# Transformer block: gated attention, pooling, cross-attention, with Strassen-Winograd style products

A Trainium2 kernel in Tile, and a series of changes to it. Each change is traced through the code, then its result is given.

The kernel streams weight pieces ("subs") by DMA into a ring of four `raw` tiles. ScalarE and VectorE split the pieces into float32r high and low parts, mostly in the `wh` and `wl` rings of five, and TensorE multiplies them with split activations into PSUM banks taken by `bank` and returned by `done`. Pairs of column strips (A, B, U, O) run over 16 quads, and the quads that `fast_quads` names for a pair use seven block products instead of eight. Attention heads, pooling and norms are hung on slot numbers by `at` and `first_at`, so they interleave with the weight stream. Long-lived buffers share tags such as `X0` to `X7`, each with one slot, and the framework's dependency tracking and slot hand-over order the engines.

## The inputs

The reference program's inputs, by name, type and shape:

~~~text
x: float32 [1, 256, 4096]
mem: float32 [1, 256, 4096]
g_mix_pre: float32 [1, 4096]
w_in: float32 [1, 4096, 12288]
rel_bias: float32 [1, 16, 192]
w_pool: float32 [1, 4, 512, 512]
pool_scale: float32 [1, 2048]
w_out: float32 [1, 4096, 4096]
g_mix_post: float32 [1, 4096]
g_xa_pre: float32 [1, 4096]
g_mem: float32 [1, 4096]
w_xq: float32 [1, 4096, 1024]
w_xk: float32 [1, 4096, 1024]
w_xv: float32 [1, 4096, 1024]
w_xo: float32 [1, 1024, 4096]
g_xa_post: float32 [1, 4096]
~~~

## The kernel

This version passes the check below. Parts that the changes do not touch are left out, as marked.

~~~python
from contextlib import ExitStack
import numpy as np
import concourse.bass as bass
import concourse.tile as tile
from concourse import mybir
from concourse._compat import with_exitstack
from concourse.masks import make_identity
F32 = mybir.dt.float32
F32R = mybir.dt.float32r
AF = mybir.ActivationFunctionType
OP = mybir.AluOpType
AX = mybir.AxisListType
P = 128
S = 256
D = 4096
KT = D // P
NH = 16
HD = 128
XH = 4
XHD = 256
CHUNK = 64
REL_MAX = 128
EPS = 1e-6
SUB = 1024
WINDOWS = (2, 4, 8, 16)
NEG_INF = -1e30
G_MIX_PRE, G_MIX_POST, G_XA_PRE, G_MEM, G_XA_POST = 0, 32, 64, 96, 128
POOL_SCALE = 160
INV_COUNT = 176
NVEC = INV_COUNT + 4 * 16
XO_HEAD = 6
TAIL = 8
PAIRS = ([p for g in range(4) for p in (("A", g), ("B", g))] + [("U", g) for g in range(4)]
         + [("O", m) for m in range(4)])
DIRECT = (("A", 0), ("O", 0))
FAST = {"in": (2, 4, 6, 8, 10, 12, 14), "out": (2, 4, 6, 8, 10, 12, 14)}
QUADS = KT // 2
POOL_AT = {7: 0, 9: 2}
def stage_of(pair):
    return "first" if pair == ("A", 0) else "out" if pair[0] == "O" else "in"
def fast_quads(pair):
    if pair in DIRECT:
        return ()
    f = FAST[stage_of(pair)]
    if pair == ("B", 0):
        return tuple(c for c in f if c > 7)
    if pair in (("U", 1), ("U", 2), ("U", 3)):
        return tuple(c for c in f if c != 6)
    return f
def plain_late(pair):
    return pair[0] == "O" or pair == ("B", 0)
def strips(pair):
    kind, j = pair
    a, b = {"A": (32, 48), "B": (0, 16), "U": (64, 80), "O": (0, 4)}[kind]
    w = 8 if kind == "O" else 4
    return [[o + w * j + c for c in range(4)] for o in (a, b)]
def plan():
    def cols(kind, c):
        return [[(kind, c, 8 * s + i) for i in range(8)] for s in range(KT // 8)]
    def strip(kind, g, k):
        return [(kind, g, k), (kind, g, k + 1)]
    def pool(g, c):
        return [[("pool", g, c + j, i) for j in range(2) for i in range(4)]]
    subs, meta = [], []
    def put(new):
        subs.extend(new)
        meta.extend([None] * len(new))
    for i, pair in enumerate(PAIRS):
        kind = "out" if pair[0] == "O" else "in"
        n1, n2 = strips(pair)
        for o in range(QUADS):
            if o in POOL_AT and i and PAIRS[i - 1][0] == "U":
                put(pool(PAIRS[i - 1][1], POOL_AT[o]))
            for half in range(2):
                subs.append([(kind, c, 2 * o + half) for c in n1 + n2])
                meta.append((pair, o, half))
    for k in range(0, KT, 2):
        put([[("xk", k)], [("xk", k + 1)], strip("xv", 0, k)])
# ... lines 79 to 89 left out
def stream_order():
    return plan()[0]
@with_exitstack
def block_kernel(ctx: ExitStack, tc: tile.TileContext, x, mem, ws, relb, vecs, out):
# ... lines 94 to 96 left out
    WB = 5
    RAWB = 4
    MB = 6
    const = ctx.enter_context(tc.tile_pool(name="const", bufs=1))
    wpool = ctx.enter_context(tc.tile_pool(name="wpool", bufs=1))
    com = ctx.enter_context(tc.tile_pool(name="com", bufs=1))
    scratch = ctx.enter_context(tc.tile_pool(name="scratch", bufs=1, space=bass.MemoryType.DRAM))
    psum = ctx.enter_context(tc.tile_pool(name="psum", bufs=1, space=bass.MemoryType.PSUM))
# ... lines 105 to 107 left out
    def bank(name):
        tag = free_banks.pop(0)
        t = psum.tile([P, 512], F32, tag=tag, name=name)
        owner[id(t)] = (tag, t)
        return t
    def done(t):
        free_banks.append(owner.pop(id(t))[0])
    def buf(tag, shape, name, dtype=F32, bufs=1):
        return com.tile(shape, dtype, tag=tag, name=name, bufs=bufs)
    tasks, firsts = {}, {}
    def at(i, f, *a):
        tasks.setdefault(i, []).append((f, a))
    def first_at(i, f, *a):
        firsts.setdefault(i, []).append((f, a))
    def pairs(ap):
        return ap.rearrange("p (a b) -> p a b", b=S)
    def tiles(ap):
        return ap.rearrange("p (a b) -> p a b", b=P)
    def tok(t):
        return slice(t * P, t * P + P)
    V, A, T_ = nc.vector, nc.scalar, nc.tensor
    tt = buf("T", [P, 1536], "tt")
    ev = {k: buf(f"e_{k}", [P, 512], f"e_{k}") for k in ("t", "u2", "u3", "c")}
    raws, Hs, Ls = {}, {}, {}
    held = {}
    def load_sub(s, cuts=1):
        if s < n:
            raws[s] = wpool.tile([P, SUB], F32, tag="raw", name="raw", bufs=RAWB)
            w = SUB // cuts
            for j in range(cuts):
                nc.sync.dma_start(raws[s][:, j * w:j * w + w], ws[s][:, j * w:j * w + w])
    def piece(src, cuts=1, to=None):
        w = src.shape[1]
        if to:
            h, l = to()
        else:
            h = wpool.tile([P, SUB], F32R, tag="wh", name="wh", bufs=WB)[:, :w]
            l = wpool.tile([P, SUB], F32R, tag="wl", name="wl", bufs=WB)[:, :w]
        for j in range(cuts):
            c = slice(j * w // cuts, (j + 1) * w // cuts)
            A.copy(h[:, c], src[:, c])
            V.tensor_sub(l[:, c], src[:, c], h[:, c].bitcast(F32))
        return h, l
    def fast(s):
        m = meta[s]
        return m[1] in fast_quads(m[0])
    def split_sub(s, cuts=1):
        Hs[s], Ls[s] = piece(raws.pop(s), cuts, held.get(s))
        load_sub(s + RAWB)
    def quad_sums(s):
        r1, r2 = raws[s], raws[s + 1]
        V.tensor_sub(tt[:, 0:512], r2[:, 512:], r1[:, 512:])
        V.tensor_sub(r1[:, 512:], r1[:, 512:], r1[:, :512])
# ... lines 161 to 170 left out
    def quad_rest(s):
        Hs[s]["t3"] = piece(tt[:, 0:1024])
        Hs[s]["t4"] = piece(tt[:, 1024:1536])
    jobs = {}
    for s in range(n):
        m = meta[s]
        wide = m and m[0] not in DIRECT
        if wide and fast(s):
            if m[2] == 0:
                for j, f in enumerate((quad_sums, quad_split, quad_rest)):
                    jobs.setdefault(s - 3 + j, []).append((f, (s,)))
        else:
            i = s - (2 if wide and m[1] > fast_quads(m[0])[0] else 3)
            jobs.setdefault(i, []).append((split_sub, (s, 1 if s else 2)))
    def split_act(dst, src, g):
        A.activation(dst[0], src, AF.Copy, scale=g)
        V.scalar_tensor_tensor(dst[1], src, g, dst[0].bitcast(F32), op0=OP.mult, op1=OP.subtract)
    def split_copy(h, l, src):
        A.copy(h, src)
        V.tensor_sub(l, src, h.bitcast(F32))
    class Rms:
        def __init__(self, name, acc, sqs, dg, R):
            self.name, self.acc, self.sqs, self.dg, self.R = name, acc, sqs, dg, R
            self.fresh, self.sq, self.i = True, None, 0
        def square(self, src):
            if self.fresh:
                A.activation(pairs(self.acc), src, AF.Square)
                self.fresh = False
            else:
                self.sq = pairs(self.sqs[self.i % 2])[:, :src.shape[1], :]
                self.i += 1
                A.activation(self.sq, src, AF.Square)
        def add(self):
            if self.sq is not None:
                a = pairs(self.acc)
                V.tensor_add(a, a, self.sq)
                self.sq = None
        def sums(self):
            self.p = bank("ms")
            src = pairs(self.acc)
            for t in range(2):
                for j in range(2):
                    T_.matmul(self.p[:, t:t + 1], src[:, j, tok(t)], ones[:, 0:1], start=t + j == 0, stop=j == 1,
                              skip_group_check=True)
        def root(self, src=None):
            v = const.tile([P, 2], F32, name=f"v_{self.name}")
            V.tensor_scalar(v, self.p[:, 0:2] if src is None else src, 1.0 / D, EPS, op0=OP.mult, op1=OP.add)
            if src is None:
                done(self.p)
            self.r = const.tile([P, 2], F32, name=f"r_{self.name}")
            nc.gpsimd.tensor_tensor(out=self.r, in0=v, in1=half, op=OP.pow)
            if self.dg is not None:
                V.tensor_mul(tiles(self.dg), ident[:, None, :].to_broadcast([P, 2, P]),
                             self.r[:, :, None].to_broadcast([P, 2, P]))
        def spread(self):
            self.q = bank("mr")
            T_.matmul(self.q[:, :S], ones, self.dg, start=True, stop=True)
        def keep(self):
            A.copy(self.R, self.q[:, :S])
            done(self.q)
        def all_at(self, i):
            at(i, self.sums)
            first_at(i + 1, self.root)
            if self.dg is not None:
                at(i + 2, self.spread)
                first_at(i + 3, self.keep)
    def mm_cols(acc, H, L, kk, X, first, last):
        w = slice(kk * P, kk * P + P)
        T_.matmul(acc, H[:, w], X, start=first, stop=last, skip_group_check=True)
        T_.matmul(acc[:, :S], L[:, w], X[:, :S], start=False, stop=last, skip_group_check=True)
    def mm_block(acc, xs, w, first, last):
        T_.matmul(acc, xs[0], w[0], start=first, stop=False)
        T_.matmul(acc, xs[1], w[0], start=False, stop=False)
        T_.matmul(acc, xs[0], w[1], start=False, stop=last)
    def mm_tokens(accs, H, L, w, X, first, last):
        for t in range(2):
            mm_block(accs[t], (X[:, tok(t)], X[:, S + t * P:S + t * P + P]), (H[:, w], L[:, w]), first, last)
    def gather(acc, dst, t):
        A.copy(t, acc[:, S:])
        V.tensor_add(dst, acc[:, :S], t)
        done(acc)
    accs = {}
    where = {}
    slot, first_slot, end_slot = {}, {}, {}
    for i, s in enumerate(subs):
        if meta[i]:
            slot[meta[i]] = i
            first_slot.setdefault(meta[i][0], i)
            end_slot[meta[i][0]] = i + 1
            continue
        for t in s:
            where.setdefault(t[:-1], {})[t[-1]] = i
    def begin(*key):
        return min(where[key].values())
    def end(*key):
        return max(where[key].values())
    HOME = {}
    APART = "in", 14
    EXTRA = {(2, "A21"): ("X4", 0), (4, "A21"): ("X4", 1), (6, "A21"): ("X5", 0), (6, "D1"): ("X5", 1),
             (14, "A11"): ("X5", 2)}
    for stage, units, homes in (
            ("in", (6, 7), (("Fb1", (0, 1, 3, 5)), ("Fb2", (7, 9)), ("Fa1", (2, 4, 6, 11, 13)),
                            ("Fa2", (8, 10, 12, 15, 14)))),
            ("out", (4, 8), (("Fb1", (0, 1, 2, 4)), ("Fb2", (3, 5, 7)), ("Fa1", (6, 8, 9, 10, 11)),
                             ("Fa2", (12, 13, 14, 15))))):
        for tag, cs in homes:
            o = 0
            for c in cs:
                HOME[stage, c] = tag, o, units[c in FAST[stage] and (stage, c) != APART]
                o += HOME[stage, c][2]
    for c in range(QUADS):
        HOME["first", c] = f"Fa{1 + c // 8}", 4 * (c % 8), 4
    forms = {tag: buf(tag, [P, 256 * u], tag, dtype=F32R)
             for tag, u in (("Fa1", 33), ("Fa2", 33), ("Fb1", 24), ("Fb2", 12))}
    PLACE = {
        "in": ("A12", "A22", "S4", "S1", "S2", "S3", "A11"),
        "out": ("A11", "A21", "A12", "A22", "S4", "S1", "S2", "S3"),
    }
    extra = {}
    def block(stage, c):
        tag, o, u = HOME[stage, c]
        f = forms[tag][:, 256 * o:256 * (o + u)]
        return tiles(f[:, :u * P]), tiles(f[:, u * P:])
    def unit(pair, c, half, name):
        stage = stage_of(pair)
        h, l = block(stage, c)
        if stage != "first" and c in FAST[stage]:
            if name in ("X1", "X2"):
                name = f"A{name[1]}{half + 1}"
            if name == "D":
                name = ("S3", "D1")[half]
            if stage == "in" and (c, name) in extra:
                return extra[c, name]
            u = PLACE[stage].index(name)
        else:
            u = ("X1", "X2", "D").index(name) + (3 if stage == "in" else 2) * half
        return h[:, u, :], l[:, u, :]
    def sums_of(a11, a21, a12, a22, dst):
        V.tensor_add(dst[:, 1, :], a21, a22)
        V.tensor_sub(dst[:, 2, :], dst[:, 1, :], a11)
        V.tensor_sub(dst[:, 3, :], a11, a21)
        V.tensor_sub(dst[:, 0, :], a12, dst[:, 2, :])
    def products(pair, o, half):
        if pair in DIRECT:
            return (("c11", "X1", 0), ("c21", "X2", 0), ("c12", "X1", 1), ("c22", "X2", 1))
        if o in fast_quads(pair):
            if half == 0:
                return (("P2", "A12", ("b2", 0)), ("P3", "S4", ("b2", 1)), ("P1", "A11", ("b1", 0)),
                        ("P5", "S1", ("b1", 1)))
            return ("P7", "S3", ("t3", 0)), ("P6", "S2", ("t3", 1)), ("P4", "A22", ("t4", 0))
        if plain_late(pair):
            return ("P2", "X1", 0), ("P4", "X2", 0), ("P3", "X1", 1), ("Q", "X2", 1)
        return ("P2", "X1", 0), ("P4", "X2", 0), ("P3", "D", 1), ("P5", "X2", 1)
    left = {}
    for pair in PAIRS:
        for o in range(QUADS):
            for half in range(2):
                for k, _, _ in products(pair, o, half):
                    left[pair, k] = left.get((pair, k), 0) + 1
    open_banks = {}
    def mm_pair(i):
        pair, o, half = meta[i]
        if fast(i):
            w = Hs.pop(i - 1) if half else Hs[i]
        else:
            w = Hs.pop(i), Ls.pop(i)
        for k, xname, wn in products(pair, o, half):
            key = pair, k
            start = key not in open_banks
            if start:
                open_banks[key] = bank(k)
            left[key] -= 1
            if fast(i):
# ... lines 344 to 347 left out
            c = slice(512 * wn, 512 * wn + 512)
            mm_block(open_banks[key], unit(pair, o, half, xname), (h[:, c], l[:, c]), start, left[key] == 0)
    def take(pair, k):
        assert left[pair, k] == 0
        b = open_banks.pop((pair, k))
        done(b)
        return b
    def result(pair):
        names = ("t", "u3", "u2", "c") if plain_late(pair) else ("t", "c", "u2", "u3")
        return dict(zip(("c11", "c21", "c12", "c22"), (ev[k] for k in names)))
    def early(pair):
        t, u2, u3, c = ev["t"], ev["u2"], ev["u3"], ev["c"]
        A.copy(t, take(pair, "P1"))
        V.tensor_add(u2, t, take(pair, "P6"))
        V.tensor_add(u3, u2, take(pair, "P7"))
        if plain_late(pair):
            p5 = take(pair, "P5")
            V.tensor_add(u2, u2, p5)
            V.tensor_add(c, u3, p5)
    def late1(pair):
        r, t, u2, u3, c = result(pair), ev["t"], ev["u2"], ev["u3"], ev["c"]
        if pair in DIRECT:
            for j, k in enumerate(("c11", "c21")):
                A.activation(r[k], take(pair, k), AF.Copy, scale=rx.r[:, j:j + 1] if pair == ("A", 0) else 1.0)
            return
        V.tensor_add(t, t, take(pair, "P2"))
        V.tensor_add(r["c21"], u3, take(pair, "P4"))
    def late2(pair):
        r, t, u2, u3, c = result(pair), ev["t"], ev["u2"], ev["u3"], ev["c"]
        if pair in DIRECT:
            for j, k in enumerate(("c12", "c22")):
                A.activation(r[k], take(pair, k), AF.Copy, scale=rx.r[:, j:j + 1] if pair == ("A", 0) else 1.0)
        elif plain_late(pair):
# ... lines 381 to 387 left out
    def turn(pair, k, dst, scale=1.0):
        src, p = result(pair)[k], bank("tn")
        for c in range(4):
            T_.transpose(p[:, c * P:(c + 1) * P], src[:, c * P:(c + 1) * P], ident)
        if scale == 1.0:
            A.copy(dst, tiles(p))
        else:
            A.activation(dst, tiles(p), AF.Copy, scale=scale)
        done(p)
    def gate(pair, k):
        g, th = result(pair)[k], hd["x7"][:, 512:]
        A.activation(th, g, AF.Tanh, scale=0.5)
        V.scalar_tensor_tensor(g, th, 1.0, g, op0=OP.add, op1=OP.mult)
    for pair in PAIRS:
        if pair not in DIRECT:
            at(slot[pair, fast_quads(pair)[-1], 1] + 1, early, pair)
        e = end_slot[pair]
        at(e, late1, pair)
        at(e + 1, late2, pair)
    xch = {}
    hd = {"x7": buf("X7", [P, 1024], "x7"), "x6": buf("X6", [P, 1024], "x6")}
    rx = Rms("x", ev["t"], (ev["u2"], ev["u3"]), hd["x7"][:, 0:256], hd["x7"][:, 256:512])
    def load_x(c, key, eng=None):
        xch[key, c] = pairs(tt[:, 512 * (c % 3):512 * (c % 3) + 512])
        (eng or nc.sync).dma_start(xch[key, c], x[c])
    def x_prep(c):
        h, l = block("first", c)
        for j in range(2):
            k = 2 * c + j
            split_act((h[:, 2 * j:2 * j + 2, :], l[:, 2 * j:2 * j + 2, :]), tiles(xch[0, c][:, j, :]),
                      gv[:, G_MIX_PRE + k:G_MIX_PRE + k + 1])
    def x_stat(c):
        rx.square(xch.pop((0, c)))
        rx.add()
    rx.all_at(KT // 2 - 1)
    def x_forms(c):
        src = xch.pop((1, c))
        ft = tiles(hd["ft"][c % 2])
        R = tiles(rx.R)
        spots = ((6, 8), (0, 2)) if c in FAST["in"] else ((0, 2), (3, 5))
        for j in range(2):
            k = 2 * c + j
            a, b = spots[j]
            V.scalar_tensor_tensor(ft[:, a:b, :], tiles(src[:, j, :]), gv[:, G_MIX_PRE + k:G_MIX_PRE + k + 1], R,
                                   op0=OP.mult, op1=OP.mult)
        if c in FAST["in"]:
            sums_of(ft[:, 6, :], ft[:, 7, :], ft[:, 0, :], ft[:, 1, :], ft[:, 2:6, :])
        else:
            q = ft[:, :6, :].rearrange("p (k f) b -> p k f b", f=3)
            V.tensor_sub(q[:, :, 2, :], q[:, :, 0, :], q[:, :, 1, :])
    def x_split(c):
        ft = tiles(hd["ft"][c % 2])
        h, l = block("in", c)
        split_copy(h, l, ft[:, :h.shape[1], :])
        for k, (name, u) in enumerate((("A21", 7), ("A11", 6), ("D1", 2))):
            if (c, name) in EXTRA:
                tag, o = EXTRA[c, name]
                e = hd[tag][:, 256 * o:256 * o + 256]
                extra[c, name] = e[:, :P], e[:, P:]
                if name == "D1":
                    V.tensor_sub(ft[:, u, :], ft[:, 0, :], ft[:, 1, :])
                split_copy(*extra[c, name], ft[:, u, :])
    def x_buffers():
        hd["ft"] = [buf(tag, [P, 1024], "ft") for tag in ("X2", "X3")]
        for tag in ("X4", "X5"):
            hd[tag] = buf(tag, [P, 1024], f"extra{tag[1]}", dtype=F32R)
    first = KT // 2 + 3
    at(first - 3, x_buffers)
    for c in range(QUADS):
        i = first + (3 * c) // 2
        at(i - 3, load_x, c, 1)
        first_at(i, x_forms, c)
    for c in range(QUADS):
        first_at(first + (3 * c) // 2 + 1, x_split, c)
    def a_gates(hg):
        gate(("A", hg), "c12")
        gate(("A", hg), "c22")
    def a_keep(hg):
        r = result(("A", hg))
        if hg == 0:
            hd["v"] = buf("X0", [P, 1024], "v")[:, :512], hd["x6"][:, :512]
            hd["sg"] = buf("X1", [P, 4, S], "sg")
        for t in range(2):
            A.copy(hd["v"][t], r[f"c{t + 1}1"])
    def a_turn(hg, t):
        turn(("A", hg), ("c12", "c22")[t], hd["sg"][:, :, tok(t)], 0.5)
    def b_turn(hg, j):
        if hg == 0:
            hd["qk"[j]] = buf(("X2", "X3")[j], [P, 4, S], "qk"[j])
        for t in range(2):
            turn(("B", hg), f"c{t + 1}{j + 1}", hd["qk"[j]][:, :, tok(t)])
    def head_bias(h):
        nc.sync.dma_start(hd["x6"][:, 512:896], relb[h])
    def head_scores(h):
        p, q, k = bank("sc"), hd["q"][:, h % 4, :], hd["k"][:, h % 4, :]
        T_.matmul(p[:, 0:P], q[:, 0:P], k[:, 0:P], start=True, stop=False, skip_group_check=True)
        T_.matmul(p[:, P:384], q[:, P:], k, start=False, stop=True, skip_group_check=True)
        hd["s", h] = p
    parts = (slice(0, P), slice(P, 384))
    def head_max(h):
        e, p = hd["x7"][:, :384], hd.pop(("s", h))
        V.scalar_tensor_tensor(e, p[:, :384], HD ** -0.5, hd["x6"][:, 512:896], op0=OP.mult, op1=OP.add)
        done(p)
        st = buf("st", [P, 8], "st", bufs=2)
        for t, c in enumerate(parts):
            V.reduce_max(st[:, t:t + 1], e[:, c], axis=AX.X)
        V.tensor_scalar(st[:, 2:4], st[:, 0:2], -1.0, None, op0=OP.mult)
        hd["p", h] = e, st
    def head_exp(h):
        e, st = hd["p", h]
        for t, c in enumerate(parts):
            A.activation(e[:, c], e[:, c], AF.Exp, bias=st[:, 2 + t:3 + t], accum_out=st[:, 4 + t:5 + t])
    def head_soft(h):
        e, st = hd.pop(("p", h))
        V.reciprocal(st[:, 6:8], st[:, 4:6])
        for t, c in enumerate(parts):
            A.activation(e[:, c], e[:, c], AF.Copy, scale=st[:, 6 + t:7 + t])
        hd["p", h] = e
    def head_turn(h):
        p, e = bank("pt"), hd.pop(("p", h))
        for j in range(3):
            T_.transpose(p[:, j * P:(j + 1) * P], e[:, j * P:(j + 1) * P], ident)
        hd["pt", h] = p
    def head_turned(h):
        p = hd.pop(("pt", h))
        if h == 0:
            hd["t"] = buf("X4", [P, 1024], "ptc")[:, :384]
        A.copy(hd["t"], p[:, :384])
        done(p)
    def head_att(h):
        p, v, t = bank("at"), hd["v"], hd["t"]
        c = slice((h % 4) * P, (h % 4) * P + P)
        T_.matmul(p[:, :S], v[0][:, c], t[:, :S], start=True, stop=False, skip_group_check=True)
        T_.matmul(p[:, P:S], v[1][:, c], t[:, S:], start=False, stop=True, skip_group_check=True)
        hd["at", h] = p
    yd = scratch.tile([QUADS, P, 2, S], F32, name="yd")
    def head_y(h):
        p = hd.pop(("at", h))
        y = hd["sg"][:, h % 4, :]
        V.tensor_mul(y, p[:, :S], y)
        done(p)
    def y_store(kt, src, j):
        nc.sync.dma_start(yd[kt // 2][:, kt % 2, :], hd[src][:, j, :])
    for hg in range(4):
        e = end_slot["A", hg]
        at(e + (3 if hg else 11), a_gates, hg)
        at(e + (6 if hg else 13), a_keep, hg)
        for t in range(2):
            at(e + (10 if hg else 13) + 2 * t, a_turn, hg, t)
        e = end_slot["B", hg]
        at(e + 2, b_turn, hg, 0)
        at(e + 3, b_turn, hg, 1)
        for j in range(4):
            h, o = 4 * hg + j, e + 6 + 7 * j
            at(o - 3, head_bias, h)
            at(o, head_scores, h)
            first_at(o + 1, head_max, h)
            at(o + 2, head_exp, h)
            first_at(o + 3, head_soft, h)
            at(o + 5, head_turn, h)
            first_at(o + 6, head_turned, h)
            at(o + 9, head_att, h)
            at(o + 10, head_y, h)
            at(o + 12, y_store, h, "sg", j)
    pg = {}
    def pool_u(g):
        if g == 0:
            for k, tag in (("u", "X2"), ("w", "X3")):
                pg[k] = buf(tag, [P, 4, S + 16], k)
                V.memset(pg[k][:, :, 0:16], 0.0)
            pg["d"] = [None, None]
        for t in range(2):
            turn(("U", g), f"c{t + 1}1", pg["u"][:, :, 16 + t * P:16 + t * P + P])
    def pool_sum(g, b, j):
        step, o = 1 << j, 2 * (1 - j % 2)
        src = pg["w"][:, o:o + 2, :] if j else pg["u"][:, 2 * b:2 * b + 2, :]
        o = 2 * (j % 2)
        V.tensor_add(pg["w"][:, o:o + 2, 16:], src[:, :, 16:], src[:, :, 16 - step:S + 16 - step])
    def pool_d(g, b):
        u = pg["u"][:, 2 * b:2 * b + 2, :]
        o = 2 * (g % 2)
        w = pg["w"][:, o:o + 2, :]
        f = buf("f", [P, 2, 16], "f")
        ic = gv[:, INV_COUNT + 16 * g:INV_COUNT + 16 * g + 16][:, None, :].to_broadcast([P, 2, 16])
        V.tensor_mul(f, w[:, :, 16:32], ic)
        d = w[:, :, 16:]
        V.scalar_tensor_tensor(d, d, 1.0 / WINDOWS[g], u[:, :, 16:], op0=OP.mult, op1=OP.subtract)
        V.tensor_sub(d[:, :, 0:16], f, u[:, :, 16:32])
        if g == 0 or b and g == 3:
            pg["d"][b] = buf("X5" if g else ("X4", "X0")[b], [P, 2, 512], f"d{b}", dtype=F32R)
        hl = pg["d"][b]
        A.copy(hl[:, :, :S], d)
    def pool_rest(g, b):
        hl, o = pg["d"][b], 2 * (g % 2)
        V.tensor_sub(hl[:, :, S:], pg["w"][:, o:o + 2, 16:], hl[:, :, :S].bitcast(F32))
    def pool_turn(g, t):
        turn(("U", g), ("c12", "c22")[t], hd["sg"][:, :, tok(t)], 0.5)
    def pool_y(g, c):
        p = accs.pop(("pool", g, c))
        for j in range(2):
            y = hd["sg"][:, c + j, :]
            k = POOL_SCALE + 4 * g + c + j
            V.scalar_tensor_tensor(y, p[:, j * S:j * S + S], gv[:, k:k + 1], y, op0=OP.mult, op1=OP.mult)
        done(p)
    for g in range(4):
        e = end_slot["U", g]
        at(e + 2, pool_u, g)
        for b in range(2):
# ... lines 596 to 607 left out
    def load_y(c):
        if c < 4 and c % 2 == 0:
            hd["yin", c // 2] = buf(("X0", "X6")[c // 2], [P, 2, 2, S], "yin")
        ych[c] = hd["yin", c % 4 // 2][:, c % 2, :, :]
        nc.sync.dma_start(ych[c], yd[c])
    def y_sums(c):
        u = ych[c].rearrange("p a (t b) -> p (a t) b", b=P)
        ych[c] = [u]
        if c in FAST["out"]:
            t = tiles(tt[:, 512 * (c // 2 % 2):512 * (c // 2 % 2) + 512])
            sums_of(u[:, 0, :], u[:, 1, :], u[:, 2, :], u[:, 3, :], t)
            ych[c].append(t)
    def y_round(c):
        for j, t in enumerate(ych[c]):
            A.copy(block("out", c)[0][:, 4 * j:4 * j + 4, :], t)
    def y_rest(c):
        h, l = block("out", c)
        for j, t in enumerate(ych.pop(c)):
            V.tensor_sub(l[:, 4 * j:4 * j + 4, :], t, h[:, 4 * j:4 * j + 4, :].bitcast(F32))
    for c in range(QUADS):
# ... lines 628 to 633 left out
    ssq = const.tile([P, 2, 8], F32, name="ssq")
    def x2(k, m=1):
        return x2t[k // 4][:, k % 4:k % 4 + m, :]
    def o_turn(m, s):
        if m == 0 and s == 0:
            x2t.extend(buf(f"X{j}", [P, 4, S], f"x2_{j}") for j in range(8))
        for t in range(2):
            turn(("O", m), f"c{t + 1}{s + 1}", x2t[2 * m + s][:, :, tok(t)])
    def o_sq(m, s):
        for t in range(2):
            b = result(("O", m))[f"c{t + 1}{s + 1}"]
            A.activation(b, b, AF.Square, accum_out=ssq[:, t, 2 * m + s:2 * m + s + 1])
# ... lines 646 to 650 left out
    e_out = end_slot["O", 3] - 1
    ry = Rms("y", None, None, tt[:, 768:1024], ev["c"][:, 0:256])
    def y_root():
        s = const.tile([P, 2], F32, name="s_y")
        V.reduce_sum(s, ssq, axis=AX.X)
        ry.root(s)
# ... lines 657 to 660 left out
    def late_buffers():
        lc = late["lc"] = buf("Fb1", [P, 6144], "lc")
        late["k"] = [pairs(lc[:, 1024 * j:1024 * j + 1024]) for j in range(2)]
        late["v"] = [pairs(lc[:, 2048 + 1024 * j:2048 + 1024 * j + 1024]) for j in range(2)]
        late["qe"] = pairs(lc[:, 4096:5120]).rearrange("p (a b) c -> p a (b c)", b=2)
        late["xt"] = [lc[:, 5120 + 512 * j:5120 + 512 * j + 512] for j in range(2)]
        rm.acc, rm.sqs = lc[:, 3072:3584], (lc[:, 3584:4096], lc[:, 4096:4608])
        late["m"] = buf("Fb2", [P, MB, 512], "mhl", dtype=F32R)
    mch, mHL = {}, {}
    rm = Rms("m", None, None, None, None)
    count = [0]
    def load_m(c, j):
        if j and c % 4 > 1:
            mch[c] = pairs(ev[("u2", "u3")[c % 2]])
        else:
            mch[c] = late["v"][j][:, 2 * (c % 2):2 * (c % 2) + 2, :]
        nc.sync.dma_start(mch[c], mem[c])
    def m_prep(kt, stat):
        mHL[kt] = late["m"][:, count[0] % MB, :]
        count[0] += 1
        split_act((mHL[kt][:, :S], mHL[kt][:, S:]), mch[kt // 2][:, kt % 2, :], gv[:, G_MEM + kt:G_MEM + kt + 1])
        if kt % 2:
            c = mch.pop(kt // 2)
            if stat:
                rm.square(c)
    def m_pass(slots, home, stat=False):
        for kt, i, j in slots:
            if kt % 2 == 0:
                at(j, load_m, kt // 2, home)
            at(i, m_prep, kt, stat)
            if stat and kt % 2:
                at(i + 1, rm.add)
    uses = sorted(where["xk",].items())
    at(uses[0][1] - 8, late_buffers)
    m_pass([(k, i - 3, i - 6) for k, i in uses], 0, True)
    rm.all_at(uses[-1][1])
    m_pass([(k, i - 2, i - 6) for k, i in sorted(where["xv", 1].items())], 1)
    kv = {}
    def xk_keep(j):
        a = accs["xk",][j]
        kv["kt"] = late["xt"][j % 2]
        A.activation(kv["kt"], a, AF.Copy, scale=rm.r[:, j // 2:j // 2 + 1])
        done(a)
    def xk_turn(j):
        t, s = divmod(j, 2)
        p = bank("kp")
        for c in range(4):
            T_.transpose(p[:, c * P:(c + 1) * P], kv["kt"][:, c * P:(c + 1) * P], ident)
        A.copy(late["k"][s][:, :, tok(t)], tiles(p))
        done(p)
    def xv_keep(s):
        for t, a in enumerate(accs.pop(("xv", s))):
            A.activation(late["v"][s][:, 2 * t:2 * t + 2, :], pairs(a), AF.Copy, scale=rm.r[:, t:t + 1])
            done(a)
# ... lines 715 to 721 left out
    def h2HL(k):
        return h2[k // 16][:, k % 16, :]
    def load_x2(c):
        t = late["k"][c // 2 % 2]
        for j in range(2):
            x2c[c + j] = t[:, 2 * j:2 * j + 2, :]
            nc.sync.dma_start(x2c[c + j], x[c + j])
    def x2_sum(c):
        if c == 0:
            for j in range(2):
                h2[j] = buf(f"Fa{j + 1}", [P, 16, 512], "h2HL", dtype=F32R)
        for k in (2 * c, 2 * c + 1):
            V.scalar_tensor_tensor(x2(k)[:, 0, :], x2(k)[:, 0, :], gv[:, G_MIX_POST + k:G_MIX_POST + k + 1], ry.R,
                                   op0=OP.mult, op1=OP.mult)
        V.tensor_add(x2(2 * c, 2), x2(2 * c, 2), x2c.pop(c))
    def x2_split(c):
        r2.square(x2(2 * c, 2))
        for k in (2 * c, 2 * c + 1):
            split_act((h2HL(k)[:, :S], h2HL(k)[:, S:]), x2(k)[:, 0, :], gv[:, G_XA_PRE + k:G_XA_PRE + k + 1])
        r2.add()
# ... lines 742 to 751 left out
    def scaled(key, dst, R):
        s = tt[:, 512:768]
        gather(accs.pop(key), s, tt[:, 0:256])
        V.tensor_mul(dst, s, R.R)
    def xq_keep(c):
        scaled(("xq", c), late["qe"][:, 0, (c % 2) * S:(c % 2) * S + S], r2)
    sc = XHD ** -0.5
    def xa_scores(h):
        p, q, k = bank("xs"), pairs(late["qe"][:, 0, :]), late["k"][h // 2]
        for i in range(2):
            for j in range(2):
                T_.matmul(p[:, i * S:(i + 1) * S], q[:, j, i * P:(i + 1) * P], k[:, 2 * (h % 2) + j, :],
                          start=j == 0, stop=j == 1)
        xa["s", h] = p
    def xa_max(h):
        xa["st"] = buf("st", [P, 8], "xst", bufs=2)
        V.reduce_max(xa["st"][:, 0:2], pairs(xa["s", h]), axis=AX.X)
        V.tensor_scalar(xa["st"][:, 2:4], xa["st"][:, 0:2], -sc, None, op0=OP.mult)
    def xa_exp(h):
        p, e, st = xa.pop(("s", h)), pairs(late["qe"][:, 1, :]), xa["st"]
        for i in range(2):
            A.activation(e[:, i, :], p[:, i * S:(i + 1) * S], AF.Exp, bias=st[:, 2 + i:3 + i], scale=sc,
                         accum_out=st[:, 4 + i:5 + i])
        done(p)
        xa["e", h] = e, st
    def xa_soft(h):
        e, st = xa.pop(("e", h))
        V.reciprocal(st[:, 6:8], st[:, 4:6])
        for i in range(2):
            V.tensor_scalar(e[:, i, :], e[:, i, :], st[:, 6 + i:7 + i], None, op0=OP.mult)
        xa["p", h] = e
    def xa_turn(h):
        p, e = bank("xt"), xa.pop(("p", h))
        for j in range(2):
            for i in range(2):
                T_.transpose(p[:, j * S + i * P:j * S + (i + 1) * P], e[:, i, j * P:(j + 1) * P], ident)
        xa["pt", h] = p
    def xa_turned(h):
        t, p = pairs(late["xt"][h % 2]), xa.pop(("pt", h))
        A.copy(t, pairs(p))
        done(p)
        xa["pt", h] = t
    def xa_att(h):
        p, t = bank("xat"), xa.pop(("pt", h))
        for d in range(2):
            for j in range(2):
                v = late["v"][h // 2][:, 2 * j + h % 2, d * P:(d + 1) * P]
                T_.matmul(p[:, d * S:(d + 1) * S], v, t[:, j, :], start=j == 0, stop=j == 1)
        xa["at", h] = p
    def xa_out(h):
        if h == 0:
            xa["o"] = buf("Fa2", [P, 16, 512], "xoHL", dtype=F32R)
        a = xa.pop(("at", h))
        p, o = pairs(a), xa["o"][:, 2 * h:2 * h + 2, :]
        A.copy(o[:, :, :S], p)
        V.tensor_sub(o[:, :, S:], p, o[:, :, :S].bitcast(F32))
        done(a)
# ... lines 809 to 833 left out
    def xo_keep(c):
        if c == 0:
            y2["y"] = buf("Fa1", [P, KT, S], "y2")
        gather(accs.pop(("xo", c)), y2["y"][:, c, :], tt[:, 256 * (c % 2):256 * (c % 2) + 256])
    def xo_sq(c):
        rz.square(y2["y"][:, c:c + 2, :])
    def xo_add(c):
        rz.add()
        for k in (c, c + 1):
            V.tensor_scalar(y2["y"][:, k, :], y2["y"][:, k, :], gv[:, G_XA_POST + k:G_XA_POST + k + 1], None,
                            op0=OP.mult)
# ... lines 845 to 851 left out
    def hold_upper(j):
        r = xa["o"][:, 8 + 4 * j:12 + 4 * j, :].rearrange("p a b -> p (a b)")
        return r[:, :SUB], r[:, SUB:]
    def hold_forms():
        r = buf("Fb2", [P, 2, SUB], "wtail", dtype=F32R)
        return r[:, 0, :], r[:, 1, :]
# ... lines 858 to 861 left out
    zs = const.tile([P, 2, 2], F32, name="zs")
    def tail_base():
        rz.sums()
        z["base"] = const.tile([P, 2], F32, name="z_base")
        V.tensor_scalar(z["base"], rz.p[:, 0:2], 1.0 / D, EPS, op0=OP.mult, op1=OP.add)
        done(rz.p)
    def tail_stat(t, j):
        A.activation(ev["u2"], accs["xo", j, t] if t and j else ev["tc"[j]], AF.Square, accum_out=zs[:, t, j:j + 1])
        b = z["b"] = z["base"][:, t:t + 1] if j == 0 else z["b"]
        v = const.tile([P, 1], F32, name=f"v_z{t}{j}")
        V.tensor_scalar(v, zs[:, t, j:j + 1], 1.0 / D, b, op0=OP.mult, op1=OP.add)
        z["b"] = v
    def tail_root(t):
        r = z["r", t] = const.tile([P, 1], F32, name=f"r_z{t}")
        nc.gpsimd.tensor_tensor(out=r, in0=z["b"], in1=half[:, 0:1], op=OP.pow)
        V.tensor_scalar(tt[:, 768:896], ident, r[:, 0:1], None, op0=OP.mult)
    def tail_spread(t):
        z["q", t] = bank("mr")
        T_.matmul(z["q", t][:, :P], ones, tt[:, 768:896], start=True, stop=True)
    def tail_copy(t, j):
        a = accs.pop(("xo", j, t))
        A.copy(ev["tc"[j]], a)
        done(a)
    def tail_turn(t, j):
        p = z["p", j] = bank("tn")
        for c in range(4):
            T_.transpose(p[:, c * P:(c + 1) * P], ev["tc"[j]][:, c * P:(c + 1) * P], ident)
    def tail_gain(t, j):
        p = z.pop(("p", j))
        for c in range(4):
            k = first_tail + 4 * j + c
            V.tensor_scalar(y2["y"][:, k, tok(t)], p[:, c * P:(c + 1) * P], gv[:, G_XA_POST + k:G_XA_POST + k + 1],
                            None, op0=OP.mult)
        done(p)
    def tail_scale(t, a, b):
        y = y2["y"][:, a:b, tok(t)]
        V.tensor_mul(y, y, z["q", t][:, :P][:, None, :].to_broadcast([P, b - a, P]))
        if b == (first_tail if t else KT):
            done(z["q", t])
    def tail_out(t, eng, a, b):
        y = y2["y"][:, a:b, tok(t)]
        eng.tensor_add(y, y, x2(a, b - a)[:, :, tok(t)])
        (nc.scalar if t and eng is nc.gpsimd else nc.sync).dma_start(out[:, a:b, tok(t)], y)
    def tail_last(j):
        a, e = accs.pop(("xo", j, 1), None), ev["tc"[j]]
        A.activation(e, e if a is None else a, AF.Copy, scale=z["r", 1])
        if a is not None:
            done(a)
    def tail_end(j):
        p = z.pop(("p", j))
        a = first_tail + 4 * j
        for c in range(4):
            V.scalar_tensor_tensor(y2["y"][:, a + c, tok(1)], p[:, c * P:(c + 1) * P],
                                   gv[:, G_XA_POST + a + c:G_XA_POST + a + c + 1], x2(a + c)[:, 0, tok(1)],
                                   op0=OP.mult, op1=OP.add)
        done(p)
        nc.sync.dma_start(out[:, a:a + 4, tok(1)], y2["y"][:, a:a + 4, tok(1)])
# ... lines 919 to 964 left out
    def mm_pool(key, H, L, kk, kt):
        c = key[2]
        if c % 2 == 0 and kt == 0:
            accs[key] = bank("pool")
        acc = accs["pool", key[1], c - c % 2][:, S * (c % 2):S * (c % 2) + S]
        X, w = pg["d"][kt // 2][:, kt % 2, :], slice(kk * P, kk * P + P)
        for j, (a, b) in enumerate(((H, X[:, :S]), (H, X[:, S:]), (L, X[:, :S]))):
            T_.matmul(acc, a[:, w], b, start=kt + j == 0, stop=kt == 3 and j == 2, skip_group_check=True)
    def mm(i):
# ... lines 974 to 977 left out
        H, L = Hs.pop(i), Ls.pop(i)
        for kk, t in enumerate(subs[i]):
# ... lines 980 to 991 left out
            else:
                if kind == "xq":
                    X = h2HL(kt)
                else:
                    X = xa["o"][:, kt, :]
                mm_cols(accs[key], H, L, kk, X, first, last)
    gv = const.tile([P, NVEC], F32, name="gv")
# ... lines 999 to 1005 left out
    ident = const.tile([P, P], F32, name="ident")
    make_identity(nc, ident)
    ones = const.tile([P, P], F32, name="ones")
    V.memset(ones, 1.0)
    half = const.tile([P, 2], F32, name="half")
    V.memset(half, -0.5)
    A.activation(const.tile([P, 2], F32, name="warm"), half, AF.Exp)
# ... lines 1013 to 1036 left out
    def cols(a):
        return np.ascontiguousarray(a.reshape(a.shape[0] // P, P, -1))
# ... lines 1039 to 1062 left out
def bias_tiles(rel_bias):
    def tile_of(q0, nk):
        q, k = q0 + np.arange(P)[:, None], np.arange(nk)[None, :]
        b = rel_bias[0][:, np.clip(q - k, -(CHUNK - 1), REL_MAX) + CHUNK - 1]
        return np.where((k // CHUNK <= q // CHUNK)[None], b, np.float32(NEG_INF))
    return np.ascontiguousarray(np.concatenate([tile_of(0, P), tile_of(P, S)], axis=2).astype(np.float32))
def kernel(**inputs):
# ... lines 1070 to 1072 left out
    def tokens(a):
        t = a[0].T.reshape(KT // 2, 2, P, S)
        return np.ascontiguousarray(t.transpose(0, 2, 1, 3))
# ... lines 1076 to 1090 left out
    args = [nc.dram_tensor(k, a.shape, mybir.dt.from_np(a.dtype), kind="ExternalInput").ap() for k, a in arrays.items()]
    args.append(nc.dram_tensor("out_dram", (P, KT, S), F32, kind="ExternalOutput").ap())
# ... lines 1093 to 1098 left out
~~~

## The check

Each version is built for the chip and then run in the instruction-level simulator with its race detector on. The run must end, and the outputs must be finite and agree with the reference within bounds. A version can fail by a data race (a PSUM bank conflict among them), a semaphore race, a deadlock, NaN or inf, wrong values, a read of memory that it has not written, or a refusal by the build. The simulator fills memory that was never written with NaN and refuses most reads of bytes that still belong to an earlier tile. Tile gives a tile its slot at its first write; tiles of one tag take their slots in the order in which the code first writes them, while other ready work may be reordered; a deadlock over slots is found when the kernel is built.

## Change 1, to the kernel above

This one passes the check and is taken as given; a later change starts from it.

~~~diff
--- before.py
+++ after.py
@@ -42,11 +42,7 @@
     if pair in DIRECT:
         return ()
     f = FAST[stage_of(pair)]
-    if pair == ("B", 0):
-        return tuple(c for c in f if c > 7)
-    if pair in (("U", 1), ("U", 2), ("U", 3)):
-        return tuple(c for c in f if c != 6)
-    return f
+    return tuple(c for c in f if c > 7) if pair == ("B", 0) else f
 def plain_late(pair):
     return pair[0] == "O" or pair == ("B", 0)
 def strips(pair):
@@ -297,9 +293,7 @@
         if stage != "first" and c in FAST[stage]:
             if name in ("X1", "X2"):
                 name = f"A{name[1]}{half + 1}"
-            if name == "D":
-                name = ("S3", "D1")[half]
-            if stage == "in" and (c, name) in extra:
+            if stage == "in" and (name == "A21" or name == "A11" and (stage, c) == APART):
                 return extra[c, name]
             u = PLACE[stage].index(name)
         else:
@@ -439,18 +433,19 @@
         ft = tiles(hd["ft"][c % 2])
         h, l = block("in", c)
         split_copy(h, l, ft[:, :h.shape[1], :])
-        for k, (name, u) in enumerate((("A21", 7), ("A11", 6), ("D1", 2))):
-            if (c, name) in EXTRA:
-                tag, o = EXTRA[c, name]
-                e = hd[tag][:, 256 * o:256 * o + 256]
-                extra[c, name] = e[:, :P], e[:, P:]
-                if name == "D1":
-                    V.tensor_sub(ft[:, u, :], ft[:, 0, :], ft[:, 1, :])
-                split_copy(*extra[c, name], ft[:, u, :])
+        if ("in", c) == APART:
+            e = hd["x5"][:, 0, 256:512]
+            extra[c, "A11"] = e[:, :P], e[:, P:]
+            split_copy(*extra[c, "A11"], ft[:, 6, :])
+        if c in FAST["in"] and c not in fast_quads(("B", 0)):
+            j = FAST["in"].index(c)
+            e = hd["extra"][:, 256 * j:256 * j + 256]
+            extra[c, "A21"] = e[:, :P], e[:, P:]
+            split_copy(*extra[c, "A21"], ft[:, 7, :])
     def x_buffers():
         hd["ft"] = [buf(tag, [P, 1024], "ft") for tag in ("X2", "X3")]
-        for tag in ("X4", "X5"):
-            hd[tag] = buf(tag, [P, 1024], f"extra{tag[1]}", dtype=F32R)
+        hd["extra"] = buf("X4", [P, 1024], "extra", dtype=F32R)
+        hd["x5"] = buf("X5", [P, 2, 512], "x5", dtype=F32R)
     first = KT // 2 + 3
     at(first - 3, x_buffers)
     for c in range(QUADS):
@@ -465,10 +460,11 @@
     def a_keep(hg):
         r = result(("A", hg))
         if hg == 0:
-            hd["v"] = buf("X0", [P, 1024], "v")[:, :512], hd["x6"][:, :512]
+            vs = buf("X0", [P, 1024], "vs", dtype=F32R)
+            hd["vs"] = vs[:, :512], vs[:, 512:]
             hd["sg"] = buf("X1", [P, 4, S], "sg")
-        for t in range(2):
-            A.copy(hd["v"][t], r[f"c{t + 1}1"])
+        split_copy(*hd["vs"], r["c11"])
+        A.copy(hd["x6"][:, :512], r["c21"])
     def a_turn(hg, t):
         turn(("A", hg), ("c12", "c22")[t], hd["sg"][:, :, tok(t)], 0.5)
     def b_turn(hg, j):
@@ -478,10 +474,22 @@
             turn(("B", hg), f"c{t + 1}{j + 1}", hd["qk"[j]][:, :, tok(t)])
     def head_bias(h):
         nc.sync.dma_start(hd["x6"][:, 512:896], relb[h])
+    def head_qk_split(h):
+        if "hl" not in hd:
+            hd["hl"] = buf("X4", [P, 2, 512], "ahl", dtype=F32R)
+            hd["ql"] = hd["x5"][:, 0, :256]
+        d, q = hd["hl"], hd["ql"]
+        split_copy(d[:, 0, :S], d[:, 0, S:], hd["k"][:, h % 4, :])
+        split_copy(q[:, :P], q[:, P:], hd["q"][:, h % 4, P:])
+    def mm3(o, w, wl, x, xl, start, stop):
+        T_.matmul(o, w, x, start=start, stop=False, skip_group_check=True)
+        T_.matmul(o, w, xl, start=False, stop=False, skip_group_check=True)
+        T_.matmul(o, wl, x, start=False, stop=stop, skip_group_check=True)
     def head_scores(h):
-        p, q, k = bank("sc"), hd["q"][:, h % 4, :], hd["k"][:, h % 4, :]
-        T_.matmul(p[:, 0:P], q[:, 0:P], k[:, 0:P], start=True, stop=False, skip_group_check=True)
-        T_.matmul(p[:, P:384], q[:, P:], k, start=False, stop=True, skip_group_check=True)
+        p, d, q = bank("sc"), hd["hl"], hd["ql"]
+        T_.matmul(p[:, 0:P], hd["q"][:, h % 4, 0:P], hd["k"][:, h % 4, 0:P], start=True, stop=False,
+                  skip_group_check=True)
+        mm3(p[:, P:384], q[:, :P], q[:, P:], d[:, 0, :S], d[:, 0, S:], False, True)
         hd["s", h] = p
     parts = (slice(0, P), slice(P, 384))
     def head_max(h):
@@ -510,15 +518,15 @@
         hd["pt", h] = p
     def head_turned(h):
         p = hd.pop(("pt", h))
-        if h == 0:
-            hd["t"] = buf("X4", [P, 1024], "ptc")[:, :384]
-        A.copy(hd["t"], p[:, :384])
+        A.copy(hd["x7"][:, 128:512], p[:, :384])
         done(p)
+    def head_pt_split(h):
+        split_copy(hd["hl"][:, 1, :S], hd["hl"][:, 1, S:], hd["x7"][:, 128:384])
     def head_att(h):
-        p, v, t = bank("at"), hd["v"], hd["t"]
+        p, vs, d = bank("at"), hd["vs"], hd["hl"]
         c = slice((h % 4) * P, (h % 4) * P + P)
-        T_.matmul(p[:, :S], v[0][:, c], t[:, :S], start=True, stop=False, skip_group_check=True)
-        T_.matmul(p[:, P:S], v[1][:, c], t[:, S:], start=False, stop=True, skip_group_check=True)
+        mm3(p[:, :S], vs[0][:, c], vs[1][:, c], d[:, 1, :S], d[:, 1, S:], True, False)
+        T_.matmul(p[:, P:S], hd["x6"][:, c], hd["x7"][:, 384:512], start=False, stop=True, skip_group_check=True)
         hd["at", h] = p
     yd = scratch.tile([QUADS, P, 2, S], F32, name="yd")
     def head_y(h):
@@ -540,12 +548,14 @@
         for j in range(4):
             h, o = 4 * hg + j, e + 6 + 7 * j
             at(o - 3, head_bias, h)
+            at(o - 2, head_qk_split, h)
             at(o, head_scores, h)
             first_at(o + 1, head_max, h)
             at(o + 2, head_exp, h)
             first_at(o + 3, head_soft, h)
             at(o + 5, head_turn, h)
             first_at(o + 6, head_turned, h)
+            at(o + 6, head_pt_split, h)
             at(o + 9, head_att, h)
             at(o + 10, head_y, h)
             at(o + 12, y_store, h, "sg", j)
@@ -555,7 +565,7 @@
             for k, tag in (("u", "X2"), ("w", "X3")):
                 pg[k] = buf(tag, [P, 4, S + 16], k)
                 V.memset(pg[k][:, :, 0:16], 0.0)
-            pg["d"] = [None, None]
+            pg["d"] = [hd["hl"], None]
         for t in range(2):
             turn(("U", g), f"c{t + 1}1", pg["u"][:, :, 16 + t * P:16 + t * P + P])
     def pool_sum(g, b, j):
@@ -573,8 +583,8 @@
         d = w[:, :, 16:]
         V.scalar_tensor_tensor(d, d, 1.0 / WINDOWS[g], u[:, :, 16:], op0=OP.mult, op1=OP.subtract)
         V.tensor_sub(d[:, :, 0:16], f, u[:, :, 16:32])
-        if g == 0 or b and g == 3:
-            pg["d"][b] = buf("X5" if g else ("X4", "X0")[b], [P, 2, 512], f"d{b}", dtype=F32R)
+        if b and g in (0, 3):
+            pg["d"][1] = buf("X5" if g else "X0", [P, 2, 512], "d1", dtype=F32R)
         hl = pg["d"][b]
         A.copy(hl[:, :, :S], d)
     def pool_rest(g, b):
~~~

## Change 2, on top of change 1

This one passes the check and is taken as given; a later change starts from it.

~~~diff
--- before.py
+++ after.py
@@ -262,8 +262,6 @@
         return max(where[key].values())
     HOME = {}
     APART = "in", 14
-    EXTRA = {(2, "A21"): ("X4", 0), (4, "A21"): ("X4", 1), (6, "A21"): ("X5", 0), (6, "D1"): ("X5", 1),
-             (14, "A11"): ("X5", 2)}
     for stage, units, homes in (
             ("in", (6, 7), (("Fb1", (0, 1, 3, 5)), ("Fb2", (7, 9)), ("Fa1", (2, 4, 6, 11, 13)),
                             ("Fa2", (8, 10, 12, 15, 14)))),
~~~

## Change 3, to the kernel above

~~~diff
--- before.py
+++ after.py
@@ -299,7 +299,7 @@
                 name = f"A{name[1]}{half + 1}"
             if name == "D":
                 name = ("S3", "D1")[half]
-            if stage == "in" and (c, name) in extra:
+            if (c, name) in extra:
                 return extra[c, name]
             u = PLACE[stage].index(name)
         else:
@@ -450,7 +450,7 @@
     def x_buffers():
         hd["ft"] = [buf(tag, [P, 1024], "ft") for tag in ("X2", "X3")]
         for tag in ("X4", "X5"):
-            hd[tag] = buf(tag, [P, 1024], f"extra{tag[1]}", dtype=F32R)
+            hd[tag] = buf(tag, [P, 1024], "extra", dtype=F32R)
     first = KT // 2 + 3
     at(first - 3, x_buffers)
     for c in range(QUADS):
@@ -511,7 +511,7 @@
     def head_turned(h):
         p = hd.pop(("pt", h))
         if h == 0:
-            hd["t"] = buf("X4", [P, 1024], "ptc")[:, :384]
+            hd["t"] = buf("X4", [P, 384], "ptc")
         A.copy(hd["t"], p[:, :384])
         done(p)
     def head_att(h):
~~~

The change lets `unit` consult `extra` at the "out" stage too, gives both `x_buffers` float32r tiles the name `extra`, and shrinks `ptc` to 384 columns. Two things are to be checked: whether every "out" lookup in `unit` returns a view of `block("out", c)`, and whether `ptc` at 384 columns covers all that `head_turned` writes and `head_att` reads while sharing tag `X4`.

("O", 0) is in `DIRECT`, so its quads ask for "X1" and "X2". Quads 2 and 4 are in `FAST["out"]`, so at half 0 "X2" becomes "A21". `x_split` stored (2, "A21") and (4, "A21") as views of the `X4` tile `extra`. Without the stage test `unit` returns those views, not `block("out", c)`, and `extra` gains readers at slots 394 and 398.

At 384 columns `ptc` covers the copy in `head_turned` and both reads, `t[:, :S]` and `t[:, S:]`. Its slot is the trouble: `X4` has one. `head_turned` of head 0, at slot 76, must wait until quads 2 and 4 of ("O", 0) have read `extra`. Quad 2 adds to bank `c21` after quad 0 does. Quad 0 reads `block("out", 0)`, filled from `yd[0]`, which `y_store` writes for heads 0 and 1 after `head_att`. That function reads `ptc`, so the circle is closed.

The stuck copy also leaves the bank `pt` full, so its tag's next tile waits. The wrong operand in the "out" products is a second fault, but the build stops first.

Verdict: it deadlocks.

Result: the version deadlocked.

~~~text
DeadlockException: Deadlock detected!
Tile ptc_1919 (needed by I-1920, InstTensorCopy from kernel.py::515) is waiting for a slot of tag 'X4' of pool 'com' (bufs=1); all of that tag's slots are held by extra_559.
Tile raw_1925 (needed by I-1926, InstDMACopy from kernel.py::138) is waiting for a slot of tag 'raw' (without tag= or offset=, a tile's tag is its name) of pool 'wpool' (bufs=4); all of that tag's slots are held by raw_1832, raw_1855, raw_1878, raw_1880.
Tile sc_1947 (needed by I-1948, InstMatmult from kernel.py::483) is waiting for a slot of tag 'b6' of pool 'psum' (bufs=1); all of that tag's slots are held by pt_1903.
If the tiles on a line above must be live at the same time, raise bufs= for their tag or give some of them another tag.
  line 1093, in kernel: with tile.TileContext(nc) as tc:
~~~

## Change 4, to the kernel above

~~~diff
--- before.py
+++ after.py
@@ -299,7 +299,7 @@
                 name = f"A{name[1]}{half + 1}"
             if name == "D":
                 name = ("S3", "D1")[half]
-            if stage == "in" and (c, name) in extra:
+            if (c, name) in extra:
                 return extra[c, name]
             u = PLACE[stage].index(name)
         else:
~~~

The change removes the test for the "in" stage from the lookup in `extra` inside `unit`. Two things are to be checked: whether no quad and name requested by an `O` pair is a key of `extra`, and whether the `X4` and `X5` tiles of `x_buffers` still own their slots at every read of a view that the lookup returns.

`x_split` makes five keys: (2, "A21") and (4, "A21") on `X4`, and (6, "A21"), (6, "D1") and (14, "A11") on `X5`. ("O", 0) is in `DIRECT` and has no fast quads, so `unit` renames its "X1" and "X2" at half 0 to "A11" and "A21" for every quad in `FAST["out"]`. Quads 2, 4, 6 and 14 therefore hit keys, and the first place fails.

The `X4` tile now has readers at slots 394 and 398 and keeps its single slot until then. `ptc` wants that slot at 76, when `head_turned` copies the bank `pt` of head 0. The late readers in turn need `ptc`. Their products into `c21` follow quad 0's product in the same bank, and quad 0 reads `block("out", 0)`. `y_round` fills that from `yd[0]`, `y_store` wrote `yd[0]` from `head_y`, and `head_y` needs `head_att` of head 0, which reads `hd["t"]`.

So `ptc` waits for `X4`, `X4` for ("O", 0), and ("O", 0) for `ptc`. Bank `pt` stays held as well. The input forms in "out" products would also give wrong sums, but the build never gets past the circle.

Verdict: it deadlocks.

Result: the version deadlocked.

~~~text
DeadlockException: Deadlock detected!
Tile ptc_1919 (needed by I-1920, InstTensorCopy from kernel.py::515) is waiting for a slot of tag 'X4' of pool 'com' (bufs=1); all of that tag's slots are held by extra4_559.
Tile raw_1925 (needed by I-1926, InstDMACopy from kernel.py::138) is waiting for a slot of tag 'raw' (without tag= or offset=, a tile's tag is its name) of pool 'wpool' (bufs=4); all of that tag's slots are held by raw_1832, raw_1855, raw_1878, raw_1880.
Tile sc_1947 (needed by I-1948, InstMatmult from kernel.py::483) is waiting for a slot of tag 'b6' of pool 'psum' (bufs=1); all of that tag's slots are held by pt_1903.
If the tiles on a line above must be live at the same time, raise bufs= for their tag or give some of them another tag.
  line 1093, in kernel: with tile.TileContext(nc) as tc:
~~~

## Change 5, to the kernel above

~~~diff
--- before.py
+++ after.py
@@ -44,7 +44,7 @@
     f = FAST[stage_of(pair)]
     if pair == ("B", 0):
         return tuple(c for c in f if c > 7)
-    if pair in (("U", 1), ("U", 2), ("U", 3)):
+    if pair in ():
         return tuple(c for c in f if c != 6)
     return f
 def plain_late(pair):
@@ -450,7 +450,7 @@
     def x_buffers():
         hd["ft"] = [buf(tag, [P, 1024], "ft") for tag in ("X2", "X3")]
         for tag in ("X4", "X5"):
-            hd[tag] = buf(tag, [P, 1024], f"extra{tag[1]}", dtype=F32R)
+            hd[tag] = buf(tag, [P, 1024], "extra", dtype=F32R)
     first = KT // 2 + 3
     at(first - 3, x_buffers)
     for c in range(QUADS):
@@ -465,7 +465,7 @@
     def a_keep(hg):
         r = result(("A", hg))
         if hg == 0:
-            hd["v"] = buf("X0", [P, 1024], "v")[:, :512], hd["x6"][:, :512]
+            hd["v"] = buf("X0", [P, 512], "v"), hd["x6"][:, :512]
             hd["sg"] = buf("X1", [P, 4, S], "sg")
         for t in range(2):
             A.copy(hd["v"][t], r[f"c{t + 1}1"])
@@ -511,7 +511,7 @@
     def head_turned(h):
         p = hd.pop(("pt", h))
         if h == 0:
-            hd["t"] = buf("X4", [P, 1024], "ptc")[:, :384]
+            hd["t"] = buf("X4", [P, 384], "ptc")
         A.copy(hd["t"], p[:, :384])
         done(p)
     def head_att(h):
~~~

The change empties the list of pairs that skip fast quad 6, renames the extra tiles, and narrows `v` and `ptc` to the columns used. Two things are to be checked: whether the `wh`, `wl` and `raw` slots suffice when a fast quad 6 precedes the pool subs in a `U` pair, and whether the narrowed `X0` and `X4` tiles cover every access through `hd["v"]` and `hd["t"]`.

In ("U", 1), which starts at 288, quad 5 is subs 298 and 299, quad 6 is 300 and 301, the pool sub is 302 and quad 7 is 303 and 304. `jobs` splits 298 and 299 at slots 296 and 297, runs quad 6's three steps at 297 to 299, and splits 302 at 299. A fast quad makes four pieces: b1, b2, t3 and t4.

With `WB = 5` each piece takes the slot of the fifth before it. b1, b2 and t3 take quad 4's, read at 296 and 297. t4 takes 298's, read at 298, and the pool piece 299's, read at 299. 303 and 304, split at 301 and 302, take b1's and b2's, read at 300. None waits for a matmul of a later slot, and ("U", 2) and ("U", 3) are laid out alike. After `split_sub(299)` raw tiles 300 to 303 fill the four `raw` slots exactly.

`A.copy(hd["v"][t], ...)` writes 512 columns and `head_att` slices at most up to 512. `hd["t"]` is written over 384 columns and read as 0:256 and 256:384. The tiles named `extra` keep separate tags.

Verdict: it passes the check.

Result: the version passed the check.

## Change 6, to the kernel above

~~~diff
--- before.py
+++ after.py
@@ -42,11 +42,7 @@
     if pair in DIRECT:
         return ()
     f = FAST[stage_of(pair)]
-    if pair == ("B", 0):
-        return tuple(c for c in f if c > 7)
-    if pair in (("U", 1), ("U", 2), ("U", 3)):
-        return tuple(c for c in f if c != 6)
-    return f
+    return tuple(c for c in f if c > 7) if pair == ("B", 0) else f
 def plain_late(pair):
     return pair[0] == "O" or pair == ("B", 0)
 def strips(pair):
~~~

The change makes quad 6 fast for `U` pairs 1 to 3, as it already is for `U` pair 0, by simplifying `fast_quads`. Two things are to be checked: whether every unit that `products` names for quad 6 has a filled place in `block` or `extra`, and whether the `wh`, `wl` and `raw` slots suffice for the fast quad beside the pool subs placed at quad 7.

A fast quad asks `unit` for A12, S4, A11, S1, S3, S2 and A22. `PLACE["in"]` lists all seven, and `HOME["in", 6]` has 7 units. `x_forms(6)` puts A11 and A21 in `ft` 6 and 7, A12 and A22 in 0 and 1, and `sums_of` fills 2 to 5 with S4, S1, S2 and S3. `x_split(6)`, at slot 29, copies `ft` 0 to 6 into the block in `PLACE` order. The keys of `extra` for quad 6 are A21 and D1, so every lookup goes to a filled unit.

Take ("U", 2), from 322: quad 6 is 334 and 335, the pool sub 336, quad 7 337 and 338, quad 8 339 and 340. The quad's pieces b1 and b2 come at 332, t3 and t4 at 333, the pool piece at 333. With five slots, t4 follows sub 332, read at 332, and the pool piece follows sub 333, read at 333. Quad 8's b1 and b2, at 337, follow t3 and t4, read at 335. Its t3, at 338, follows the pool piece, read at 336. `split_sub(336)` loads raw 340 at slot 333, ahead of `quad_sums` at 336. ("U", 1) and ("U", 3) are laid out alike, so the slots suffice.

Verdict: it passes the check.

Result: the version passed the check.

## Change 7, on top of change 2

~~~diff
--- before.py
+++ after.py
@@ -563,7 +563,7 @@
             for k, tag in (("u", "X2"), ("w", "X3")):
                 pg[k] = buf(tag, [P, 4, S + 16], k)
                 V.memset(pg[k][:, :, 0:16], 0.0)
-            pg["d"] = [hd["hl"], None]
+            pg["d"] = [None, None]
         for t in range(2):
             turn(("U", g), f"c{t + 1}1", pg["u"][:, :, 16 + t * P:16 + t * P + P])
     def pool_sum(g, b, j):
@@ -581,8 +581,8 @@
         d = w[:, :, 16:]
         V.scalar_tensor_tensor(d, d, 1.0 / WINDOWS[g], u[:, :, 16:], op0=OP.mult, op1=OP.subtract)
         V.tensor_sub(d[:, :, 0:16], f, u[:, :, 16:32])
-        if b and g in (0, 3):
-            pg["d"][1] = buf("X5" if g else "X0", [P, 2, 512], "d1", dtype=F32R)
+        if g == 0 or b and g == 3:
+            pg["d"][b] = buf("X5" if g else ("X4", "X0")[b], [P, 2, 512], f"d{b}", dtype=F32R)
         hl = pg["d"][b]
         A.copy(hl[:, :, :S], d)
     def pool_rest(g, b):
~~~

The change gives `pool_d` its own tile `d0` on tag `X4` in place of the shared `hl`, allocated at `g == 0` together with `d1` on `X0`. Two things are to be checked: whether the last head's reads of `hl` in `head_att` come before the first write of `d0`, and whether `pg["d"]` holds the right tile at every use in `pool_rest` and `mm_pool`.

Head 15 has o = 256 + 6 + 21 = 283. `head_pt_split` runs at 289 and `head_att`, the last reader of `hl`, at 292. `d0` is a new tile on `X4`, which has one slot, so its first write, `A.copy(hl[:, :, :S], d)` in `pool_d(0, 0)`, waits until every access of `ahl` is done. `head_att` does not wait in return: the ScalarE and VectorE work that fills its operands is entered by slot 289, ahead of `pool_u(0)` at 290, and it reads `vs`, `hl`, `x6` and `x7`. `mm_pool` reads `d0` only from slot 302. The order holds without a circle.

`pg["d"]` starts as two `None` entries. At `g == 0` `pool_d` sets entry 0 to `d0` and entry 1 to `d1` on `X0` before it writes them. Groups 1 and 2 rewrite those tiles. At group 3 only entry 1 moves, to `X5`, no earlier than slot 392; group 2's pool subs ran at 370 and 375, and the last quad 14 of ("U", 3) at 386 and 387. `pool_rest` indexes by the same `b`, and `mm_pool` by `kt // 2`, two planes per tile.

Verdict: it passes the check.

Result: the version passed the check.
